# A change to a kernel

A Trainium2 kernel in raw Bass. Each change is traced through the code before it is run; then its result is given, and at the end why.

## The inputs

From the reference program:

~~~python
D_MODEL = 1024
BATCH = 1
SEQ = 512
DEPTH = 2
GRID_W = 64
CTX_LEN = 256
EXPAND = 2
D_INNER = EXPAND * D_MODEL
HG_HEAD_DIM = 128
HG_HEADS = D_INNER // HG_HEAD_DIM
HG_STREAMS = 5
FT_GROUPS = 8
FT_GROUP_DIM = D_INNER // FT_GROUPS
CHUNK = 64
N_MIXERS = 2
N_HGRN = (DEPTH + 1) // 2
N_FOURIER = DEPTH // 2
EPS = 1e-6
DEPTH_2 = 1
N_META = 16
D_RNN = 1024
N_RNN_HEADS = 4
RNN_HEAD_DIM = D_RNN // N_RNN_HEADS
RNN_CONV_WIDTH = 4
RG_LRU_C = 8.0
D_CONV = 1024
CONV_WIDTH = 31
D_FF = 2816
FFN_RESIDUAL_WEIGHT = 0.5
IN_SIZES = (D_RNN, D_RNN, D_CONV, D_CONV, D_MODEL, D_MODEL)
IN_TOTAL = sum(IN_SIZES)
IN_SPLITS = tuple(int(v) for v in np.cumsum(IN_SIZES)[:-1])
_drawn_inputs = setup_inputs
def setup_inputs(seed=0):
    out = dict(first_inputs(seed))
    for name, value in second_inputs(seed + 1).items():
        if name != "x":
            out[name + "_2"] = value
    return out
def setup_inputs(seed=0):
    import zlib
    import numpy as np
    out = dict(_drawn_inputs(seed))
    spreads = {}
    factors = {'ctx': 7.924,
     'c_ctx': 8.0,
     'ada_b': 4.779,
     'norm_g': 3.14,
     'hg_lb_logits': 6.511,
     'hg_norm_g': 4.358,
     'ffn1_norm_2': 6.461,
     'mix_norm_2': 6.388,
     'b_in_2': 9.824,
     'rnn_conv_b_2': 12.127,
     'rg_b_a_2': 61.123,
     'rg_b_x_2': 49.451,
     'conv_dw_b_2': 64.0,
     'conv_ln_g_2': 61.368,
     'conv_ln_b_2': 200.0,
     'conv_b_proj_2': 200.0,
     'ffn2_norm_2': 21.987,
     'final_norm_2': 21.067}
    for name, (base, spread) in spreads.items():
        noise = np.random.default_rng([zlib.crc32(name.encode()), seed]).standard_normal(out[name].shape)
        drawn = base * np.exp(spread * noise) if base else spread * noise
        out[name] = __import__('jax').numpy.asarray(drawn.astype(out[name].dtype))
    for name, factor in factors.items():
        out[name] = (out[name] * factor).astype(out[name].dtype)
    return out
~~~

## The kernel

This version passes the check below. Parts that the changes do not touch are left out, as marked.

~~~python
from contextlib import ExitStack
import numpy as np
import concourse.bass as bass
from concourse import mybir
F32 = mybir.dt.float32
F32R = mybir.dt.float32r
I32 = mybir.dt.int32
ALU = mybir.AluOpType
ACT = mybir.ActivationFunctionType
ds = bass.ds
P = 128
D = 1024
KD = D // P
E = 2048
HEADS = E // P
T = 512
TT = T // P
TC = 256
# ... lines 19 to 23 left out
TM = META + T
# ... lines 25 to 34 left out
_sizes = [("c", 2 * KD), ("ada_b0", 16), ("gate_b", 16), ("ada_b1", 16), ("norm_g0", KD), ("norm_g1", KD),
          ("lb", 2 * 2 * HEADS), ("hg_g", 1), ("final_g", KD), ("ffn1_g", KD), ("mix_g", KD),
          ("b_in", 48), ("rw", RW * KD), ("rb", KD), ("b_a", KD), ("b_x", KD), ("lam", KD),
          ("dw", DW * KD), ("dwb", KD), ("ln_g", KD), ("ln_b", KD), ("cpb", KD), ("ffn2_g", KD),
          ("out_g", KD)]
VEC = {}
_at = 0
for _n, _s in _sizes:
# ... lines 43 to 49 stand in the diff
        self.eng, self.sem, self.base, self.i, self.per, self.n = eng, sem, 0, 0, 0, 0
    def mark(self, instruction):
        instruction.then_inc(self.sem, 1)
        self.n += 1
    def wait(self):
        self.eng.wait_ge(self.sem, self.i * self.per + self.base + self.n)
    def link(self, instruction):
        self.mark(instruction)
        self.wait()
    def enter(self, i, per):
        self.base += self.n
        self.n, self.i, self.per = 0, i, per
    def leave(self, trips):
        assert self.n == self.per, f"{self.sem.name}: {self.n} signals an iteration, not {self.per}"
        self.base += trips * self.per
        self.n, self.i, self.per = 0, 0, 0
# ... lines 66 to 68 left out
    def take(self, name, shape, dt=F32):
        size = int(np.prod(shape[1:])) * 4
        tensor = self.nc.alloc_sbuf_tensor_at(name, shape, dt, offset=self.at)
        self.at += (size + 31) // 32 * 32
        return tensor
# ... lines 74 to 77 left out
def program(nc, wts, ada_in, gate_in, x_in, ctx_in, meta_in, vec_in, mask_in, ident_in, dft_in, chan_in, out):
    nblocks = wts.shape[0]
    with ExitStack() as top:
        def sem(name):
            return top.enter_context(nc.semaphore(name))
        g = Region(nc, (nc.sbuf_base + 63) // 64 * 64)
        w_raw = g.take("w_raw", [P, 2, BLK])
        w_hi = g.take("w_hi", [P, 2, BLK], F32R)
        w_lo = g.take("w_lo", [P, 2, BLK], F32R)
        vec = g.take("vec", [P, NVEC])
        ones_d = g.take("ones_d", [P, P])
        ones_h = g.take("ones_h", [P, P])
# ... lines 90 to 95 stand in the diff
        scale = g.take("scale", [P, 3, KD])
        csil = g.take("csil", [P, KD, 2])
        c_hi = g.take("c_hi", [P, KD, 2], F32R)
        c_lo = g.take("c_lo", [P, KD, 2], F32R)
        lbt = g.take("lbt", [P, 6, 2 * HEADS])
# ... lines 101 to 147 left out
        n2 = {k: b.take(f"n2_{k}", [P, 2 if k == "tmp" else 1, TM]) for k in ("sum", "sq", "tmp")}
        n_hi, n_lo = b.take("n_hi", [P, KD, TM], F32R), b.take("n_lo", [P, KD, TM], F32R)
# ... lines 150 to 154 left out
        a_hi, a_lo = m.take("a_hi", [P, KD, T], F32R), m.take("a_lo", [P, KD, T], F32R)
        gate = m.take("gate", [P, 2, KD, T])
        mk = m.over()
        cv = mk.take("cv", [P, KD, T])
        gvs, ggs = mk.take("gvs", [P, TM]), mk.take("ggs", [P, TM])
        vpad = mk.take("vpad", [P, DW - 1 + TM])
        xpad = mk.take("xpad", [P, 2, RW - 1 + TM + 1])
        xr = mk.take("xr", [P, 2, TM])
# ... lines 163 to 172 stand in the diff
        w_loaded = [sem(f"w_loaded{s}") for s in range(2)]
        hi_ready = [sem(f"hi_ready{s}") for s in range(2)]
        lo_ready = [sem(f"lo_ready{s}") for s in range(2)]
        w_used = [sem(f"w_used{s}") for s in range(2)]
        phase_over = sem("phase_over")
        vec_in_s, x_in_s, xc_in_s, const_in_s, dft_in_s, chan_in_s, x1_in_s, meta_in_s, out_s = [
            sem(n) for n in ("vec_loaded", "x_loaded", "ctx_loaded", "const_loaded", "dft_loaded",
                             "chan_loaded", "x1_loaded", "meta_loaded", "out_stored")]
        ident_in_s = sem("ident_loaded")
        ADA_LOADS = [(ada_raw[0][:, 0:3], 0, 3), (ada_raw[0][:, 3:6], 3, 6), (ada_raw[1][:, 0:3], 6, 9),
                     (ada_raw[1][:, 3:6], 9, 12), (ada_raw[1][:, 6:8], 12, 14), (ada_raw[1][:, 8:10], 14, 16)]
        ada_loaded = [sem(f"ada_loaded{n}") for n in range(len(ADA_LOADS))]
        gate_loaded, gate_used = sem("gate_loaded"), sem("gate_used")
        consts_set = sem("consts_set")
        small = {e: sem(f"small_{e}") for e in ("act", "dve")}
        own_s = {e: sem(f"own_{e}") for e in ("act", "dve")}
        ada_done = sem("ada_done")
        acc_free = sem("acc_free")
        pe_scan, act_scan, dve_scan = sem("pe_scan"), sem("act_scan"), sem("dve_scan")
        PE_SCAN, ACT_SCAN, DVE_SCAN = 18, 7, 11
        gates_ready = sem("gates_ready")
        y_ready, y_hi_ready = sem("y_ready"), sem("y_hi_ready")
        z_taken = sem("z_taken")
        def residual_sems(tag):
            return {k: sem(f"{tag}_{k}") for k in ("res", "sq", "add")}
        def norm_sems(tag):
            return {k: sem(f"{tag}_{k}") for k in ("sum", "mean", "root", "tmp", "hi", "lo")}
        N0, N0C, N1, NFIN, NF1, NMIX, NF2, NOUT = [
            norm_sems(t) for t in ("n0", "n0c", "n1", "nfin", "nf1", "nmix", "nf2", "nout")]
        R0, R0C, RC, RF, RA, RD1, RM, RD2 = [
# ... lines 203 to 214 stand in the diff
            return t[:, j] if isinstance(j, int) else t[:, ds(j, 1)].rearrange("p a n -> p (a n)")
        def rate(j):
            return rgc[:, 6:8].rearrange("p a k -> p (a k)")[:, ds(j, 1)]
        class Stream:
            def __init__(self):
                self.base, self.i, self.per = 0, 0, 0
            def enter(self, i, per):
                self.i, self.per = i, per
            def leave(self, trips):
                self.base += trips * self.per
                self.i = self.per = 0
            def slot(self, k):
                return k % 2, self.i * (self.per // 2) + (self.base // 2 + k // 2)
            def wait_done(self, eng, k):
                s, use = self.slot(k)
                eng.wait_ge(w_used[s], use + 2)
        block = top.enter_context(nc.Block())
        @block.sync
        def _(sp):
# ... lines 234 to 243 left out
        def _(pool):
# ... lines 245 to 251 left out
            pool.wait_ge(w_used[1], 3 * HEADS + 1)
# ... lines 253 to 258 left out
            pool.wait_ge(NOUT["lo"], KD)
# ... lines 260 to 262 left out
        def _(pe):
            st = Stream()
            over = [0]
            def phase_end():
                over[0] += 1
                pe.drain().then_inc(phase_over, 1)
                pe.wait_ge(phase_over, 3 * over[0])
# ... lines 270 to 275 left out
            def take(k):
                s, use = st.slot(k)
                pe.wait_ge(lo_ready[s], use + 2)
                return s
            def tiles(s, outs, xs, ks, start, stop, first=0):
                for n, k in enumerate(ks):
                    c = slice((first + n) * P, (first + n + 1) * P)
                    last = three(outs, w_hi[:, s, c], w_lo[:, s, c], *xs(k),
                                 start=start and n == 0, stop=stop and n == len(ks) - 1)
                return last
            def whole(hi, lo, a=0, b=T):
                return lambda k: ([hi[:, k, a:b]], [lo[:, k, a:b]])
# ... lines 288 to 321 left out
            def as_cut(N, xs):
                def of(k):
                    pe.wait_ge(N["lo"], k + 1)
                    return xs(k)
                return of
            def pe_head(i, j):
                def free(k):
                    pe.wait_ge(acc_free, i * 6 + (k + 1))
                def project(k, part):
# ... lines 331 to 333 left out
                    if part == "a":
                        s = take(k)
                        free(k)
                        xs = whole(h_hi, h_lo)
                        tiles(s, [ps[:, a]], as_cut(N0, xs) if j is None and k == 0 else xs, range(4), True, False)
                    elif part == "b":
                        xs = whole(h_hi, h_lo)
# ... lines 341 to 344 left out
                    elif part == "c":
                        xs = whole(hc_hi, hc_lo, 0, TC)
# ... lines 347 to 359 left out
                def dve(n):
                    pe.wait_ge(dve_scan, j * DVE_SCAN + n)
# ... lines 362 to 424 left out
                def norm():
# ... lines 426 to 434 left out
                project(4, "b"); output(); project(5, "ada"); norm()
            st.enter(0, 6)
            pe_head(0, None)
            st.leave(1)
            with pe.Fori(0, HEADS - 1) as j:
                st.enter(j, 6)
                pe_head(j + 1, j)
            st.leave(HEADS - 1)
# ... lines 443 to 449 stand in the diff
                        o = bank2(2 * a) if n == TM else [ps[:, 2 * a]]
# ... lines 451 to 457 stand in the diff
            residual(RC, KD // 2, 2, whole(y_hi, y_lo), T)
            mean(N1, T, n1["sum"][:, 0])
            pe.wait_ge(N1["lo"], KD)
            pe.wait_ge(dft_split["dve"], 2)
            phase_end()
            def pe_group(i, j):
                def project(k):
# ... lines 465 to 468 left out
                    tiles(s, [ps[:, k % 2]], whole(g_hi, g_lo), range(8), True, True).then_inc(w_used[s], 1)
# ... lines 470 to 507 left out
            residual(RF, KD // 2, 2, whole(y_hi, y_lo), T)
            mean(NFIN, T, n1["sum"][:, 0])
            phase_end()
            mean(NF1, TM, n2["sum"][:, 0])
            def feed_forward(tags, N, last_tag, n):
                inner = halved(n_hi, n_lo) if n == TM else whole(n_hi, n_lo, META, TM)
# ... lines 514 to 529 stand in the diff
            feed_forward(("f1a", "f1b", "f1c"), NF1, RD1, TM)
            mean(NMIX, TM, n2["sum"][:, 0])
            pe.wait_ge(NMIX["lo"], KD)
            phase_end()
            with pe.Fori(0, KD // 2) as i:
                st.enter(i, 14)
                for k in range(12):
                    s = take(k)
                    pe.wait_ge(mx_acc, i * 14 + (k + 1 if k else 2))
                    if k < 6:
                        tiles(s, bank2(2 * (k % 2)), halved(n_hi, n_lo), range(KD), True, True
                              ).then_inc(w_used[s], 1)
                    else:
                        tiles(s, [ps[:, 2 * (k % 2)]], whole(n_hi, n_lo, META, TM), range(KD), True, True
                              ).then_inc(w_used[s], 1)
                for k in (12, 13):
                    s = take(k)
                    if k == 12:
                        pe.wait_ge(mx_dve, i * 12 + 4)
                    pe.wait_ge(mx_acc, i * 14 + (k + 1))
                    for m_ in range(2):
                        last = tiles(s, bank2((4 if k == 12 else 0) + 2 * m_), halved(xr_hi, xr_lo),
# ... lines 552 to 574 stand in the diff
            mean(NOUT, T, n2["sum"][:, 0])
        @block.scalar
        def _(act):
            st = Stream()
            over = [0]
            own = Own(act, own_s["act"])
            run = nc.scalar.activation
            def phase_end():
                over[0] += 1
                act.drain().then_inc(phase_over, 1)
                act.wait_ge(phase_over, 3 * over[0])
            def cut(k):
                s, use = st.slot(k)
                act.wait_ge(w_loaded[s], use * 16 + 16)
                act.wait_ge(w_used[s], use + 1)
                run(w_hi[:, s], w_raw[:, s], ACT.Copy).then_inc(hi_ready[s], 1)
            def after(k):
                st.wait_done(act, k)
                cut(k + 2)
            def root(N, acc, rt_):
                act.wait_ge(N["mean"], 1)
                run(rt_, acc, ACT.Sqrt, bias=eps[:]).then_inc(N["root"], 1)
            def norm_hi(N, hi, tmp, shift):
                for k in range(KD):
                    act.wait_ge(N["tmp"], k + 1)
                    run(hi(k), tmp(k), ACT.Identity, bias=shift(k)).then_inc(N["hi"], 1)
            def squares(R, src, sq):
                for k in range(KD):
                    if k:
                        act.wait_ge(R["add"], k)
                    run(sq, src(k), ACT.Square).then_inc(R["sq"], 1)
            def square_one(R, m_, src, sq, credit):
                act.wait_ge(R["res"], m_ + (1 + credit))
                act.wait_ge(R["add"], m_ + 2)
                run(sq, src, ACT.Square).then_inc(R["sq"], 1)
# ... lines 610 to 617 stand in the diff
            act.wait_ge(small["act"], 1)
            run(c_hi[:], csil[:], ACT.Copy).then_inc(small["act"], 1)
            act.wait_ge(consts_set, 2)
            run(lbt[:, 1:3], lbt[:, 1:3], ACT.Exp).then_inc(small["act"], 1)
            act.wait_ge(consts_set, 3)
            run(rgc[:, 1], rgc[:, 0], ACT.Exp, scale=-1.0).then_inc(small["act"], 1)
# ... lines 624 to 635 left out
            def act_head(i, j, f):
                def pe(n):
                    act.wait_ge(pe_scan, j * PE_SCAN + n)
                def dve(n):
                    act.wait_ge(dve_scan, j * DVE_SCAN + n)
                def stage(k):
# ... lines 642 to 645 left out
                    if k == 0:
                        if j is not None:
                            pe(2)
                        run(q_st[:], a, ACT.Silu).then_inc(acc_free, 1)
# ... lines 650 to 654 left out
                    elif k == 3:
# ... lines 656 to 658 left out
                        run(v_st[:, 0:TC], c[:, 0:TC], ACT.Copy).then_inc(acc_free, 1)
                    elif k == 4:
                        if j is not None:
                            act.wait_ge(z_taken, j + 1)
                        run(z_st[:], a, ACT.Silu).then_inc(acc_free, 1)
                    else:
                        run(row(ada1, i), c[:, 0:2], ACT.Identity, bias=col("ada_b1", i))
                        run(row(gates, i), c[:, 2:4], ACT.Identity, bias=col("gate_b", i)).then_inc(acc_free, 1)
                def copy(n, dst, src):
                    if j is not None:
                        pe(n)
                        run(dst, src, ACT.Copy).then_inc(act_scan, 1)
                def squares_of_output():
                    if j is not None:
                        pe(17)
                        run(osq[:], ps[:, 7], ACT.Square).then_inc(act_scan, 1)
# ... lines 675 to 710 left out
            def residual(R, trips, nb, src, sq, sums, ahead=True):
                def one(i):
                    for a in range(2):
                        for q in range(nb):
                            if ahead or not isinstance(i, int):
                                after(a * nb + q)
                        if sums:
                            square_one(R, i * 2 + a, src(i * 2 + a), sq, 2)
                if ahead:
                    with act.Fori(0, trips) as i:
                        st.enter(i, 2 * nb)
                        one(i)
                    st.leave(trips)
                else:
                    with act.Fori(0, trips - 1) as i:
                        st.enter(i, 2 * nb)
                        one(i)
                    st.leave(trips - 1)
                    one_last = trips - 1
                    for a in range(2):
                        if sums:
                            square_one(R, one_last * 2 + a, src(one_last * 2 + a), sq, 2)
# ... lines 733 to 741 left out
            def act_group(i, j):
                def pe(n):
                    act.wait_ge(pe_ft, j * 5 + n)
                def dve(n):
                    act.wait_ge(dve_ft, j * 8 + (n + 1))
                def stage(k):
# ... lines 748 to 756 left out
                    else:
                        run(zf_st[:, k - 2], ps[:, k % 2], ACT.Silu).then_inc(ft_acc, 1)
                def hi(n, dst, src):
                    if j is not None:
                        pe(n)
                        run(dst, src, ACT.Copy).then_inc(act_ft, 1)
                def tail(m_):
# ... lines 764 to 766 left out
                    run(o_sb[:], ps[:, 5 + 2 * m_, 0:256], ACT.Copy).then_inc(act_ft, 1)
                    dve(5 + 2 * m_)
                    run(row(y_hi, j * 2 + m_), yg[:], ACT.Copy).then_inc(act_ft, 1)
# ... lines 770 to 796 left out
            act.wait_ge(NFIN["sum"], 1)
            root(NFIN, ps[:, 6], n1["sq"][:, 0])
            phase_end()
            for k in range(KD):
                act.wait_ge(RA["res"], k + 1)
                if k:
                    act.wait_ge(RA["add"], k)
                run(n2["sq"][:, 0], hb[:, k], ACT.Square).then_inc(RA["sq"], 1)
            def block_norm(N, n):
                act.wait_ge(N["sum"], 1)
                if n == TM:
                    root(N, ps[:, 6:8, 0:HALF], halves(n2["sq"][:, 0]))
                    norm_hi(N, lambda k: n_hi[:, k], lambda k: n2["tmp"][:, k % 2], lambda k: zero[:])
                else:
                    root(N, ps[:, 6], n2["sq"][:, 0, 0:T])
                    norm_hi(N, lambda k: n_hi[:, k, META:TM], lambda k: n2["tmp"][:, k % 2, 0:T],
                            lambda k: zero[:])
# ... lines 814 to 829 stand in the diff
                    residual(last_R if final else RP[tag], KD // 2, 1,
                             lambda m_: row(hb, m_)[:, c0:TM], n2["sq"][:, 0, 0:n], final,
                             not (final and last))
            block_norm(NF1, TM)
            feed_forward(("f1a", "f1b", "f1c"), RD1, TM, False)
            block_norm(NMIX, TM)
# ... lines 836 to 842 stand in the diff
                    acc = ps[:, b0:b0 + 2, 0:HALF] if n == TM else ps[:, b0]
                    run(halves(dst) if n == TM else dst, acc, func, bias=bias).then_inc(mx_acc, 1)
                def b_in(kind, a):
                    return col("b_in", i * 2 + (kind * KD + a))
                def dve(n):
                    act.wait_ge(mx_dve, i * 12 + n)
                for a in range(2):
                    after(a)
                    out_of(a, xpad[:, a, RW - 1:RW - 1 + TM], ACT.Identity, b_in(0, a))
                after(2)
                for a in range(2):
                    dve(1 + a)
                    run(xr_hi[:, a], xr[:, a], ACT.Copy).then_inc(mx_act, 1)
# ... lines 856 to 870 left out
                after(12)
                for a in range(2):
                    last = run(halves(rr[:, a]), ps[:, 4 + 2 * a:6 + 2 * a, 0:HALF], ACT.Sigmoid,
                               bias=col("b_a", i * 2 + a))
                last.then_inc(mx_acc, 1)
                after(13)
                for a in range(2):
                    last = run(halves(ii[:, a]), ps[:, 2 * a:2 * a + 2, 0:HALF], ACT.Sigmoid,
# ... lines 879 to 916 stand in the diff
            block_norm(NF2, T)
            feed_forward(("f2a", "f2b", "f2c"), RD2, T, True)
            act.wait_ge(NOUT["sum"], 1)
            root(NOUT, ps[:, 6], n2["sq"][:, 0, 0:T])
        @block.vector
        def _(dve):
# ... lines 923 to 926 left out
            tt, ts, stt = v.tensor_tensor, v.tensor_scalar, v.scalar_tensor_tensor
            def phase_end():
                over[0] += 1
                dve.drain().then_inc(phase_over, 1)
                dve.wait_ge(phase_over, 3 * over[0])
            def cut(k):
                s, use = st.slot(k)
                dve.wait_ge(hi_ready[s], use + 1)
                tt(w_lo[:, s], w_raw[:, s], w_hi[:, s].bitcast(F32), ALU.subtract).then_inc(lo_ready[s], 1)
            def after(k):
                cut(k + 2)
            def sum_squares(R, n, acc, sq):
                for k in range(n):
                    dve.wait_ge(R["sq"], k + 1)
                    if k:
                        dve.wait_ge(R["add"], k)
                        tt(acc, acc, sq, ALU.add).then_inc(R["add"], 1)
                    else:
                        v.tensor_copy(acc, sq).then_inc(R["add"], 1)
            def norm_apply(N, src, gain, shift, tmp, rt_, hi, lo):
                dve.wait_ge(N["root"], 1)
                own.link(v.reciprocal(rt_, rt_))
                for k in range(KD + 1):
                    if k < KD:
                        if k > 1:
                            dve.wait_ge(N["lo"], k - 1)
                        stt(tmp(k), src(k), gain(k), rt_, ALU.mult, ALU.mult).then_inc(N["tmp"], 1)
                    if k:
                        dve.wait_ge(N["hi"], k)
                        stt(lo(k - 1), tmp(k - 1), shift(k - 1), hi(k - 1).bitcast(F32), ALU.add, ALU.subtract
                            ).then_inc(N["lo"], 1)
            def open_sums(R, acc, sq):
                v.memset(acc, 0.0).then_inc(R["add"], 1)
                v.memset(sq, 0.0).then_inc(R["sq"], 1)
            def add_square(R, m_, acc, sq):
                dve.wait_ge(R["sq"], m_ + 1)
                dve.wait_ge(R["add"], m_ + 1)
                tt(acc, acc, sq, ALU.add).then_inc(R["add"], 1)
            def close_sums(R, N, acc, sq):
                dve.wait_ge(R["sq"], KD + 1)
                dve.wait_ge(R["add"], KD + 1)
                tt(acc, acc, sq, ALU.add).then_inc(N["sum"], 1)
            for s in range(2):
                dve.sem_inc(lo_ready[s], 1)
# ... lines 971 to 983 stand in the diff
            own.link(tt(lbt[:, 0], lb[:, 0], lb[:, 1], ALU.max))
            tt(lbt[:, 1:3], lb, lbt[:, 0:1].broadcast_to([P, 2, 2 * HEADS]), ALU.subtract).then_inc(consts_set, 1)
            lam = vec[:, VEC["lam"]:VEC["lam"] + KD]
            own.link(ts(rgc[:, 0], lam, -1.0, None, ALU.mult))
            tt(rgc[:, 0], rgc[:, 0], lam, ALU.max).then_inc(consts_set, 1)
            dve.wait_ge(small["act"], 2)
            tt(c_lo[:], csil[:], c_hi[:].bitcast(F32), ALU.subtract).then_inc(consts_set, 1)
# ... lines 991 to 1011 left out
            dve.sem_inc(N0["sum"], 1)
            sum_squares(R0C, KD, st_sum[:, 1, 0:TC], st_sq[:, 0:TC])
            dve.wait_ge(R0C["add"], KD)
            dve.sem_inc(N0C["sum"], 1)
# ... lines 1016 to 1035 left out
            def dve_head(i, j, f):
# ... lines 1037 to 1087 left out
                def passed(g_):
# ... lines 1089 to 1091 left out
                    for x, n in enumerate(range(2 * g_, min(2 * g_ + 2, 5))):
                        if n == 0:
                            own.mark(v.tensor_copy(states[:, 0], acc[:, 0:2]))
                        else:
                            if x or g_ == 0:
                                own.wait()
                            for d in range(2):
                                tile_ = ORDER[d][n]
# ... lines 1100 to 1167 left out
            def residual(R, trips, nb, out_row, factor, n, sums, N=None, ahead=True):
                if sums:
                    open_sums(R, *sums)
                def one(i, cuts):
                    for a in range(2):
                        for q in range(nb):
                            if cuts:
                                after(a * nb + q)
                        st.wait_done(dve, a * nb + nb - 1)
                        r_ = out_row(i * 2 + a)
                        acc = ps[:, 2 * a:2 * a + 2, 0:HALF] if n == TM else ps[:, 2 * a]
                        r_ = halves(r_) if n == TM else r_
                        stt(r_, acc, factor(i * 2 + a), r_, ALU.mult, ALU.add).then_inc(R["res"], 1)
                        if sums:
                            add_square(R, i * 2 + a, *sums)
                n_loop = trips if ahead else trips - 1
                with dve.Fori(0, n_loop) as i:
                    st.enter(i, 2 * nb)
                    one(i, True)
                st.leave(n_loop)
                if not ahead:
                    st.enter(0, 2 * nb)
                    one(trips - 1, False)
                    st.leave(1)
                if sums:
                    close_sums(R, N, *sums)
# ... lines 1194 to 1207 left out
            def dve_group(i, j):
                def lo(n, dst, src, hi):
                    if j is not None:
                        dve.wait_ge(act_ft, j * 8 + n)
                        tt(dst, src, hi.bitcast(F32), ALU.subtract).then_inc(dve_ft, 1)
# ... lines 1213 to 1215 left out
                def mirror(m_):
# ... lines 1217 to 1219 left out
                    dve.wait_ge(act_ft, j * 8 + (5 + 2 * m_))
# ... lines 1221 to 1224 left out
                    dve.wait_ge(dve_ft, j * 8 + (5 + 2 * m_))
                    tt(yg[:], yf[:], zf_st[:, m_], ALU.mult).then_inc(dve_ft, 1)
                    dve.wait_ge(act_ft, j * 8 + (6 + 2 * m_))
# ... lines 1228 to 1255 left out
            for k in range(KD):
                stt(hb[:, k, META:TM], x1[:, k], col("final_g", k), n1["sq"][:, 0], ALU.mult, ALU.mult
                    ).then_inc(RA["res"], 1)
            sum_squares(RA, KD, n2["sum"][:, 0], n2["sq"][:, 0])
            dve.wait_ge(RA["add"], KD)
            dve.sem_inc(NF1["sum"], 1)
            def block_norm(N, name, n):
                c0 = TM - n
                norm_apply(N, lambda k: hb[:, k, c0:TM], lambda k: col(name, k), lambda k: zero[:],
                           lambda k: n2["tmp"][:, k % 2, 0:n], n2["sq"][:, 0, 0:n],
                           lambda k: n_hi[:, k, c0:TM], lambda k: n_lo[:, k, c0:TM])
# ... lines 1267 to 1284 stand in the diff
                    final = tag == tags[-1]
                    sums = (n2["sum"][:, 0, 0:n], n2["sq"][:, 0, 0:n]) if final else None
                    residual(last_R if final else RP[tag], KD // 2, 1, lambda m_: row(hb, m_)[:, c0:TM],
                             lambda m_: 0.5, n, sums, N, not (final and last))
            block_norm(NF1, "ffn1_g", TM)
            feed_forward(("f1a", "f1b", "f1c"), RD1, NMIX, TM, False)
# ... lines 1291 to 1294 left out
            with dve.Fori(0, KD // 2) as i:
                st.enter(i, 14)
                own.enter(i, PER["mix"])
                def staged(k):
                    dve.wait_ge(mx_acc, i * 14 + (k + 3))
                def mine(n):
                    dve.wait_ge(mx_dve, i * 12 + n)
                def actv(n):
                    dve.wait_ge(mx_act, i * 8 + n)
# ... lines 1304 to 1311 left out
                def product(a):
                    staged(3 + 2 * a)
                    tt(vpad[:, DW - 1:DW - 1 + TM], gvs[:], ggs[:], ALU.mult).then_inc(mx_dve, 1)
# ... lines 1315 to 1317 left out
                for a in range(2):
                    staged(a)
                    for t in range(RW):
# ... lines 1321 to 1326 left out
                        else:
                            stt(xr[:, a], src, w_, xr[:, a], ALU.mult, ALU.add).then_inc(mx_dve, 1)
                after(2)
                for a in range(2):
                    actv(1 + a)
                    tt(xr_lo[:, a], xr[:, a], xr_hi[:, a].bitcast(F32), ALU.subtract).then_inc(mx_dve, 1)
# ... lines 1333 to 1342 left out
                product(1)
                taps = [(1, t) for t in range(DW)]
                for k, count in ((9, 6), (10, 7), (11, 7), (12, 6), (13, 5)):
                    after(k)
                    for _ in range(count):
# ... lines 1348 to 1358 stand in the diff
                    own.link(v.tensor_tensor_scan(pp[:, a], rr[:, a], ii[:, a], 0.0, ALU.mult, ALU.add))
                    tt(yst[:, a], yst[:, a], pp[:, a, META:TM], ALU.mult).then_inc(mx_dve, 1)
                for a in range(2):
                    actv(7 + a)
                    tt(row(a_lo, i * 2 + a), yst[:, a], row(a_hi, i * 2 + a).bitcast(F32), ALU.subtract
                       ).then_inc(mx_dve, 1)
# ... lines 1365 to 1411 stand in the diff
            block_norm(NF2, "ffn2_g", T)
            feed_forward(("f2a", "f2b", "f2c"), RD2, NOUT, T, True)
            dve.wait_ge(NOUT["root"], 1)
            own.link(v.reciprocal(n2["sq"][:, 0, 0:T], n2["sq"][:, 0, 0:T]))
            for k in range(KD):
                stt(fin[:, k], hb[:, k, META:TM], col("out_g", k), n2["sq"][:, 0, 0:T], ALU.mult, ALU.mult
                    ).then_inc(NOUT["lo"], 1)
def _cols(a):
    return np.asarray(a).reshape(-1, P).T
def _blocks(w, ks=None):
    w = np.asarray(w)
    k, m = w.shape[0] // P, w.shape[1] // P
    tiles = w.reshape(k, P, m, P).transpose(2, 1, 0, 3)
# ... lines 1425 to 1432 left out
def _stream(i):
# ... lines 1434 to 1460 left out
        w = np.asarray(i[name][0]).reshape(4, 2, P, 2, P).transpose(0, 2, 3, 1, 4).reshape(4, P, 4 * P)
        heads.append(np.concatenate([w, np.zeros_like(w)], axis=2))
    for n in range(KD // 2):
        a, b = 2 * n, 2 * n + 1
# ... lines 1465 to 1472 stand in the diff
def _ada(i):
    a0, a1 = _blocks(i["ada_w"][0])[0], _blocks(i["ada_w"][1])[0]
    return np.ascontiguousarray(a0[:16]), np.concatenate([a0[16:], a1[16:]])
def _vectors(i):
    c = np.stack([_cols(i["c"][0]), _cols(i["c_ctx"])], axis=2).reshape(P, 2 * KD)
# ... lines 1478 to 1502 left out
    return masks, np.eye(P, dtype=np.float32), np.ascontiguousarray(seq), np.ascontiguousarray(chan)
# ... lines 1504 to 1520 left out
~~~

## The check

Each version is built for the chip and then run in the instruction-level simulator with its race detector on. The run must end, and the outputs must be finite and agree with the reference within bounds. A version can fail by a data race, a semaphore race, a deadlock, NaN or inf, wrong values, a read of memory that it has not written, or a refusal by the build. The simulator fills memory that was never written with NaN and refuses most reads of bytes that still belong to an earlier tile.

## Change 1, to the kernel above

~~~diff
--- before.py
+++ after.py
@@ -43,7 +43,7 @@
     VEC[_n] = _at
     _at += _s
 NVEC = _at
-PER = {"head": 25, "mix": 80}
+PER = {"head": 25, "mix": 72}
 ORDER = ((0, 1, 2, 3, 4), (1, 0, 5, 4, 3))
 class Own:
     def __init__(self, eng, sem):
@@ -90,6 +90,7 @@
         ident = g.take("ident", [P, P])
         eps = g.take("eps", [P, 1])
         zero = g.take("zero", [P, 1])
+        tiny = g.take("tiny", [P, 1])
         ada0 = g.take("ada0", [P, 16, 2])
         ada1 = g.take("ada1", [P, 16, 2])
         gates = g.take("gates", [P, 16, 2])
@@ -163,10 +164,10 @@
         xr_hi, xr_lo = mk.take("xr_hi", [P, 2, TM], F32R), mk.take("xr_lo", [P, 2, TM], F32R)
         yst = mk.take("yst", [P, 2, T])
         rr, ii = mk.take("rr", [P, 2, TM]), mk.take("ii", [P, 2, TM])
-        pp, dd = mk.take("pp", [P, 2, TM]), n2["tmp"][:, 0]
+        pp = mk.take("pp", [P, 2, TM])
         m = m.over()
         mg_hi, mg_lo = m.take("mg_hi", [P, KD, T], F32R), m.take("mg_lo", [P, KD, T], F32R)
-        mt = m.take("mt", [P, 2, T])
+        mt, centred_sq = m.take("mt", [P, 2, T]), m.take("centred_sq", [P, KD, T])
         m = b.over()
         fin = m.take("fin", [P, KD, T])
         ps = top.enter_context(nc.psum_tensor("ps", [P, 8, T], F32))
@@ -203,12 +204,16 @@
             residual_sems(t) for t in ("r0", "r0c", "rc", "rf", "ra", "rd1", "rm", "rd2")]
         ft_acc, pe_ft, act_ft, dve_ft = sem("ft_acc"), sem("pe_ft"), sem("act_ft"), sem("dve_ft")
         dft_split = {e: sem(f"dft_split_{e}") for e in ("act", "dve")}
-        ffn = {t: {k: sem(f"{t}_{k}") for k in ("gate", "up", "hi", "lo")}
-               for t in ("f1a", "f1b", "f1c", "f2a", "f2b", "f2c")}
+        ffn = {}
+        for f_ in ("f1", "f2"):
+            sems = {k: sem(f"{f_}_{k}") for k in ("gate", "up", "hi", "lo")}
+            ffn |= {f"{f_}{c}": (sems, n_ * 8) for n_, c in enumerate("abc")}
         RP = {t: {"res": sem(f"{t}_res")} for t in ("f1a", "f1b", "f2a", "f2b")}
         mx_acc, mx_act, mx_dve = sem("mx_acc"), sem("mx_act"), sem("mx_dve")
         ln_pe, ln_act, ln_dve = sem("ln_pe"), sem("ln_act"), sem("ln_dve")
-        mg_dve, mg_act = sem("mg_dve"), sem("mg_act")
+        ln_norm, ln_silu, ln_hi, ln_lo = [sem(f"ln_{n}") for n in ("norm", "silu", "hi", "lo")]
+        YA = {"res": sem("projection_read")}
+        mg_sum, mg_hi_s, mg_lo_s = sem("mg_sum"), sem("mg_hi_done"), sem("mg_lo_done")
         def col(name, j, n=1):
             return vec[:, ds(VEC[name] + j, n)]
         def row(t, j):
@@ -443,7 +448,7 @@
             pe_head(None, HEADS - 1)
             pe.wait_ge(dve_scan, HEADS * DVE_SCAN)
             phase_end()
-            def residual(R, trips, nb, xs, n, nk=KD):
+            def residual(R, trips, nb, xs, n, nk=KD, done=0):
                 with pe.Fori(0, trips) as i:
                     st.enter(i, 2 * nb)
                     for a in range(2):
@@ -451,7 +456,7 @@
                         for q in range(nb):
                             s = take(a * nb + q)
                             if q == 0:
-                                pe.wait_ge(R["res"], i * 2 + (a + 1))
+                                pe.wait_ge(R["res"], i * 2 + (done + a + 1))
                             tiles(s, o, xs, range(q * KD, q * KD + nk), q == 0, q == nb - 1
                                   ).then_inc(w_used[s], 1)
                 st.leave(trips)
@@ -514,16 +519,16 @@
                 xs = as_cut(N, inner)
                 hs = halved(hid_hi, hid_lo) if n == TM else whole(hid_hi, hid_lo, META, TM)
                 for tag, count in zip(tags, FF_GROUPS):
-                    S = ffn[tag]
+                    S, before = ffn[tag]
                     with pe.Fori(0, count) as i:
                         st.enter(i, 2)
                         for k, reader in ((0, "gate"), (1, "up")):
                             s = take(k)
-                            pe.wait_ge(S[reader], i + 1)
+                            pe.wait_ge(S[reader], i + (before + 1))
                             o = bank2(2 * k) if n == TM else [ps[:, 2 * k]]
                             tiles(s, o, xs if k == 0 else inner, range(KD), True, True).then_inc(w_used[s], 1)
                     st.leave(count)
-                    pe.wait_ge(S["lo"], count + 1)
+                    pe.wait_ge(S["lo"], before + count + 1)
                     R = RP.get(tag, last_tag)
                     residual(R, KD // 2, 1, hs, n, count)
                     pe.wait_ge(R["res"], KD + 2)
@@ -552,23 +557,21 @@
                                      range(2), True, True, 2 * m_)
                     last.then_inc(w_used[s], 1)
             st.leave(KD // 2)
-            phase_end()
-            pe.wait_ge(ln_dve, 1)
-            nc.tensor.matmul(ps[:, 6], ones_d[:], n2["sum"][:, 0, 0:T], start=True, stop=True).then_inc(ln_pe, 1)
-            pe.wait_ge(ln_dve, 1 + KD + 1)
-            nc.tensor.matmul(ps[:, 7], ones_d[:], n2["sum"][:, 0, 0:T], start=True, stop=True).then_inc(ln_pe, 1)
-            pe.wait_ge(ln_dve, 2 + 3 * KD)
-            phase_end()
-            with pe.Fori(0, KD) as i:
-                st.enter(i, 2)
-                s = take(0)
-                pe.wait_ge(mg_dve, i * 3 + 1)
-                tiles(s, [ps[:, 0]], whole(a_hi, a_lo), range(KD), True, True).then_inc(w_used[s], 1)
-                s = take(1)
-                tiles(s, [ps[:, 2]], whole(n_hi, n_lo), range(KD), True, True).then_inc(w_used[s], 1)
-            st.leave(KD)
-            pe.wait_ge(mg_dve, KD * 3 + 1)
-            residual(RM, KD // 2, 1, whole(mg_hi, mg_lo), T)
+            pe.wait_ge(mx_dve, (KD // 2 - 1) * 12 + 7)
+            pe.wait_ge(mx_acc, KD // 2 * 14 + 1)
+            for k in range(KD):
+                last = nc.tensor.matmul(ps[:, 6], ones_d[:], cv[:, k], start=k == 0, stop=k == KD - 1)
+            last.then_inc(ln_pe, 1)
+            phase_end()
+            residual(YA, 2, 1, whole(a_hi, a_lo), T)
+            for k in range(KD):
+                pe.wait_ge(ln_act, k + 1)
+                last = nc.tensor.matmul(ps[:, 7], ones_d[:], centred_sq[:, k], start=k == 0, stop=k == KD - 1)
+            last.then_inc(ln_pe, 1)
+            residual(YA, 2, 1, whole(a_hi, a_lo), T, done=4)
+            residual(YA, KD // 2, 1, as_cut({"lo": ln_lo}, whole(n_hi, n_lo)), T, done=8)
+            pe.wait_ge(YA["res"], 2 * KD + 2)
+            residual(RM, KD // 2, 1, as_cut({"lo": mg_lo_s}, whole(mg_hi, mg_lo)), T)
             mean(NF2, T, n2["sum"][:, 0])
             phase_end()
             feed_forward(("f2a", "f2b", "f2c"), NF2, RD2, T)
@@ -610,8 +613,8 @@
             for sem_ in (acc_free, ft_acc, mx_acc):
                 act.sem_inc(sem_, 2)
             act.sem_inc(act_scan, ACT_SCAN)
-            for tag in ffn:
-                act.sem_inc(ffn[tag]["gate"], 1)
+            for tag in ("f1a", "f2a"):
+                act.sem_inc(ffn[tag][0]["gate"], 1)
             act.wait_ge(vec_in_s, 16)
             run(csil[:], vec[:, VEC["c"]:VEC["c"] + 2 * KD].rearrange("p (k n) -> p k n", n=2), ACT.Silu
                 ).then_inc(small["act"], 1)
@@ -814,16 +817,16 @@
             def feed_forward(tags, last_R, n, last):
                 c0 = TM - n
                 for tag, count in zip(tags, FF_GROUPS):
-                    S = ffn[tag]
+                    S, before = ffn[tag]
                     with act.Fori(0, count) as i:
                         st.enter(i, 2)
                         after(0)
                         acc = ps[:, 0:2, 0:HALF] if n == TM else ps[:, 0]
                         dst = halves(sg[:]) if n == TM else sg[:, 0:n]
-                        act.wait_ge(S["up"], i + 1)
+                        act.wait_ge(S["up"], i + (before + 1))
                         run(dst, acc, ACT.Silu).then_inc(S["gate"], 1)
                         after(1)
-                        act.wait_ge(S["up"], i + 2)
+                        act.wait_ge(S["up"], i + (before + 2))
                         run(row(hid_hi, i)[:, c0:TM], hid[:, 0:n], ACT.Copy).then_inc(S["hi"], 1)
                     st.leave(count)
                     final = tag == tags[-1]
@@ -836,7 +839,7 @@
             phase_end()
             with act.Fori(0, KD // 2) as i:
                 st.enter(i, 14)
-                own.enter(i, 2)
+                own.enter(i, 4)
                 def out_of(k, dst, func, bias):
                     n = TM if k < 6 else T
                     b0 = 2 * (k % 2)
@@ -879,38 +882,48 @@
                                bias=col("b_x", i * 2 + a))
                 last.then_inc(mx_acc, 1)
                 act.wait_ge(mx_acc, i * 14 + 16)
+                dve(6)
                 for a in range(2):
                     own.link(run(pp[:, a], rr[:, a], ACT.Tanh, scale=rate(i * 2 + (KD + a))))
-                    run(rr[:, a], rr[:, a], ACT.Exp, scale=rate(i * 2 + a)).then_inc(mx_act, 1)
+                    own.link(run(rr[:, a], rr[:, a], ACT.Exp, scale=rate(i * 2 + a)))
+                    run((gvs, ggs)[a][:], rr[:, a], ACT.Square).then_inc(mx_act, 1)
                 for a in range(2):
                     dve(7 + a)
-                    run(pp[:, a], pp[:, a], ACT.Sqrt).then_inc(mx_act, 1)
+                    run(pp[:, a], pp[:, a], ACT.Sqrt, bias=tiny[:]).then_inc(mx_act, 1)
                 for a in range(2):
                     dve(9 + a)
                     run(row(a_hi, i * 2 + a), yst[:, a], ACT.Copy).then_inc(mx_act, 1)
             st.leave(KD // 2)
             own.leave(KD // 2)
             phase_end()
-            act.wait_ge(ln_pe, 1)
-            for k in range(KD):
-                act.wait_ge(ln_dve, 2 + k)
-                run(n2["sq"][:, 0, 0:T], cv[:, k], ACT.Square).then_inc(ln_act, 1)
-            act.wait_ge(ln_dve, 2 + KD)
+            with act.Fori(0, 2) as i:
+                st.enter(i, 2)
+                for a in range(2):
+                    after(a)
+                    for n in (2 * a, 2 * a + 1):
+                        act.wait_ge(ln_dve, i * 4 + (n + 1))
+                        run(row(centred_sq, i * 4 + n), row(cv, i * 4 + n), ACT.Square).then_inc(ln_act, 1)
+            st.leave(2)
             act.wait_ge(ln_pe, 2)
             run(n2["sq"][:, 0, 0:T], ps[:, 7], ACT.Sqrt, bias=eps[:]).then_inc(ln_act, 1)
-            for k in range(KD):
-                act.wait_ge(ln_dve, 3 + KD + 2 * k)
-                run(cv[:, k], cv[:, k], ACT.Silu, bias=col("ln_b", k)).then_inc(ln_act, 1)
-                act.wait_ge(ln_act, KD + 2 + 2 * k)
-                run(n_hi[:, k, 0:T], cv[:, k], ACT.Copy).then_inc(ln_act, 1)
-            phase_end()
-            with act.Fori(0, KD) as i:
+            with act.Fori(0, 2) as i:
                 st.enter(i, 2)
-                after(0)
-                after(1)
-                act.wait_ge(mg_dve, i * 3 + 3)
-                run(row(mg_hi, i), mt[:, 0], ACT.Copy).then_inc(mg_act, 1)
-            st.leave(KD)
+                for a in range(2):
+                    after(a)
+                    for n in (2 * a, 2 * a + 1):
+                        act.wait_ge(ln_norm, i * 4 + (n + 1))
+                        run(row(cv, i * 4 + n), row(cv, i * 4 + n), ACT.Silu, bias=col("ln_b", i * 4 + n)
+                            ).then_inc(ln_silu, 1)
+                        act.wait_ge(ln_silu, i * 4 + (n + 1))
+                        run(row(n_hi, i * 4 + n)[:, 0:T], row(cv, i * 4 + n), ACT.Copy).then_inc(ln_hi, 1)
+            st.leave(2)
+            with act.Fori(0, KD // 2) as i:
+                st.enter(i, 2)
+                for a in range(2):
+                    after(a)
+                    act.wait_ge(mg_sum, i * 2 + (a + 1))
+                    run(row(mg_hi, i * 2 + a), mt[:, a], ACT.Copy).then_inc(mg_hi_s, 1)
+            st.leave(KD // 2)
             residual(RM, KD // 2, 1, lambda m_: row(hb, m_)[:, META:TM], n2["sq"][:, 0, 0:T], True)
             act.wait_ge(NF2["sum"], 1)
             phase_end()
@@ -971,13 +984,14 @@
             for R in (RC, RF, RM, RD1, RD2, *RP.values()):
                 dve.sem_inc(R["res"], 2)
             dve.sem_inc(dve_ft, 1)
-            dve.sem_inc(mg_dve, 1)
-            for tag in ffn:
-                dve.sem_inc(ffn[tag]["up"], 1)
-                dve.sem_inc(ffn[tag]["lo"], 1)
+            dve.sem_inc(YA["res"], 2)
+            for tag in ("f1a", "f2a"):
+                dve.sem_inc(ffn[tag][0]["up"], 1)
+                dve.sem_inc(ffn[tag][0]["lo"], 1)
             v.memset(ones_d[:], 1.0 / D)
             v.memset(ones_h[:], 1.0 / P)
             v.memset(eps[:], EPS)
+            v.memset(tiny[:], 2.0 ** -100)
             v.memset(zero[:], 0.0).then_inc(consts_set, 1)
             dve.wait_ge(vec_in_s, 16)
             lb = vec[:, VEC["lb"]:VEC["lb"] + 4 * HEADS].rearrange("p (n c) -> p n c", n=2)
@@ -1267,18 +1281,18 @@
             def feed_forward(tags, last_R, N, n, last):
                 c0 = TM - n
                 for tag, count in zip(tags, FF_GROUPS):
-                    S = ffn[tag]
+                    S, before = ffn[tag]
                     with dve.Fori(0, count) as i:
                         st.enter(i, 2)
                         after(0)
                         after(1)
                         st.wait_done(dve, 1)
-                        dve.wait_ge(S["gate"], i + 2)
-                        dve.wait_ge(S["lo"], i + 1)
+                        dve.wait_ge(S["gate"], i + (before + 2))
+                        dve.wait_ge(S["lo"], i + (before + 1))
                         acc = ps[:, 2:4, 0:HALF] if n == TM else ps[:, 2]
                         a, b_ = (halves(hid[:]), halves(sg[:])) if n == TM else (hid[:, 0:n], sg[:, 0:n])
                         tt(a, acc, b_, ALU.mult).then_inc(S["up"], 1)
-                        dve.wait_ge(S["hi"], i + 1)
+                        dve.wait_ge(S["hi"], i + (before + 1))
                         tt(row(hid_lo, i)[:, c0:TM], hid[:, 0:n], row(hid_hi, i)[:, c0:TM].bitcast(F32),
                            ALU.subtract).then_inc(S["lo"], 1)
                     st.leave(count)
@@ -1348,11 +1362,8 @@
                         tap(*taps.pop(0))
                 for a in range(2):
                     actv(3 + a)
-                    own.mark(tt(ii[:, a], ii[:, a], xr[:, a], ALU.mult))
-                    own.link(ts(dd[:], pp[:, a], 1.0, None, ALU.add))
-                    own.link(v.reciprocal(dd[:], dd[:]))
-                    own.link(stt(pp[:, a], pp[:, a], 2.0, dd[:], ALU.mult, ALU.mult))
-                    ts(pp[:, a], pp[:, a], 2.0 ** -100, None, ALU.max).then_inc(mx_dve, 1)
+                    tt(ii[:, a], ii[:, a], xr[:, a], ALU.mult)
+                    stt(pp[:, a], (gvs, ggs)[a][:], 1.0, pp[:, a], ALU.add, ALU.mult).then_inc(mx_dve, 1)
                 for a in range(2):
                     actv(5 + a)
                     own.link(tt(ii[:, a], ii[:, a], pp[:, a], ALU.mult))
@@ -1365,47 +1376,48 @@
             st.leave(KD // 2)
             own.leave(KD // 2)
             phase_end()
-            lsum, lsq = n2["sum"][:, 0, 0:T], n2["sq"][:, 0, 0:T]
-            for k in range(KD):
-                if k == 0:
-                    own.link(v.tensor_copy(lsum, cv[:, 0]))
-                elif k < KD - 1:
-                    own.link(tt(lsum, lsum, cv[:, k], ALU.add))
-                else:
-                    tt(lsum, lsum, cv[:, k], ALU.add).then_inc(ln_dve, 1)
+            lroot = n2["sq"][:, 0, 0:T]
+            def gated(i, a, done):
+                m_ = i * 2 + (a + done)
+                after(a)
+                st.wait_done(dve, a)
+                tt(row(gate[:, 0], m_), ps[:, 2 * a], row(gate[:, 0], m_), ALU.mult).then_inc(YA["res"], 1)
             dve.wait_ge(ln_pe, 1)
-            for k in range(KD):
-                tt(cv[:, k], cv[:, k], ps[:, 6], ALU.subtract).then_inc(ln_dve, 1)
-                dve.wait_ge(ln_act, k + 1)
-                if k == 0:
-                    own.link(v.tensor_copy(lsum, lsq))
-                elif k < KD - 1:
-                    own.link(tt(lsum, lsum, lsq, ALU.add))
-                else:
-                    tt(lsum, lsum, lsq, ALU.add).then_inc(ln_dve, 1)
+            with dve.Fori(0, 2) as i:
+                st.enter(i, 2)
+                for a in range(2):
+                    for n in (2 * a, 2 * a + 1):
+                        tile_ = row(cv, i * 4 + n)
+                        tt(tile_, tile_, ps[:, 6], ALU.subtract).then_inc(ln_dve, 1)
+                    gated(i, a, 0)
+            st.leave(2)
             dve.wait_ge(ln_act, KD + 1)
-            own.link(v.reciprocal(lsq, lsq))
-            for k in range(KD):
-                stt(cv[:, k], cv[:, k], col("ln_g", k), lsq, ALU.mult, ALU.mult).then_inc(ln_dve, 1)
-                dve.wait_ge(ln_act, KD + 3 + 2 * k)
-                tt(n_lo[:, k, 0:T], cv[:, k], n_hi[:, k, 0:T].bitcast(F32), ALU.subtract).then_inc(ln_dve, 1)
-            phase_end()
-            with dve.Fori(0, KD) as i:
+            own.link(v.reciprocal(lroot, lroot))
+            with dve.Fori(0, 2) as i:
                 st.enter(i, 2)
-                own.enter(i, 1)
-                after(0)
-                after(1)
-                st.wait_done(dve, 0)
-                dve.wait_ge(mg_dve, i * 3 + 1)
-                own.mark(tt(mt[:, 0], ps[:, 0], row(gate[:, 0], i), ALU.mult))
-                st.wait_done(dve, 1)
-                stt(mt[:, 1], ps[:, 2], col("cpb", i), row(gate[:, 1], i), ALU.add, ALU.mult).then_inc(mg_dve, 1)
-                dve.wait_ge(mg_dve, i * 3 + 2)
-                tt(mt[:, 0], mt[:, 0], mt[:, 1], ALU.add).then_inc(mg_dve, 1)
-                dve.wait_ge(mg_act, i + 1)
-                tt(row(mg_lo, i), mt[:, 0], row(mg_hi, i).bitcast(F32), ALU.subtract).then_inc(mg_dve, 1)
-            st.leave(KD)
-            own.leave(KD)
+                for a in range(2):
+                    gated(i, a, 4)
+                    for n in (2 * a, 2 * a + 1):
+                        stt(row(cv, i * 4 + n), row(cv, i * 4 + n), col("ln_g", i * 4 + n), lroot,
+                            ALU.mult, ALU.mult).then_inc(ln_norm, 1)
+                    for n in (2 * a, 2 * a + 1):
+                        dve.wait_ge(ln_hi, i * 4 + (n + 1))
+                        tt(row(n_lo, i * 4 + n)[:, 0:T], row(cv, i * 4 + n),
+                           row(n_hi, i * 4 + n)[:, 0:T].bitcast(F32), ALU.subtract).then_inc(ln_lo, 1)
+            st.leave(2)
+            with dve.Fori(0, KD // 2) as i:
+                st.enter(i, 2)
+                for a in range(2):
+                    m_ = i * 2 + a
+                    after(a)
+                    st.wait_done(dve, a)
+                    stt(mt[:, a], ps[:, 2 * a], col("cpb", m_), row(gate[:, 1], m_), ALU.add, ALU.mult
+                        ).then_inc(YA["res"], 1)
+                    dve.wait_ge(YA["res"], i * 2 + (a + KD + 3))
+                    tt(mt[:, a], mt[:, a], row(gate[:, 0], m_), ALU.add).then_inc(mg_sum, 1)
+                    dve.wait_ge(mg_hi_s, m_ + 1)
+                    tt(row(mg_lo, m_), mt[:, a], row(mg_hi, m_).bitcast(F32), ALU.subtract).then_inc(mg_lo_s, 1)
+            st.leave(KD // 2)
             residual(RM, KD // 2, 1, lambda m_: row(hb, m_)[:, META:TM], lambda m_: 1.0, T,
                      (n2["sum"][:, 0, 0:T], n2["sq"][:, 0, 0:T]), NF2)
             phase_end()
@@ -1465,8 +1477,7 @@
         out += [wi[0, a], wi[0, b], wi[2, a], wi[3, a], wi[2, b], wi[3, b], wi[1, a], wi[1, b],
                 wi[4, a], wi[5, a], wi[4, b], wi[5, b], heads[0][n], heads[1][n]]
     rn, cp = _blocks(i["rnn_w_proj_2"][0])[0], _blocks(i["conv_w_proj_2"][0])[0]
-    for m in range(KD):
-        out += [rn[m], cp[m]]
+    out += [*rn, *cp]
     out += list(_blocks(i["w_out_2"][0])[0])
     out += feed_forward("ffn2")
     return np.stack(out)
~~~

### Trace

1. Hunks in order.
- `PER["mix"]` 80 to 72.
- New `tiny` [P,1] in region `g`.
- `dd` removed; `centred_sq` [P,KD,T] taken after `mt` in the overlay `m.over()`.
- `ffn` semaphores shared per f1/f2 with offsets 0, 8, 16; new `ln_norm/silu/hi/lo`, `YA`, `mg_sum/hi/lo`.
- PE `residual` gains `done`; PE `feed_forward` waits gain `before`.
- PE: mean of `cv` into `ps[:, 6]` before the barrier, variance into `ps[:, 7]`, three `YA` loops on banks 0 and 2, one barrier removed.
- ACT: credits, offsets, `own.enter(i, 4)`, `dve(6)`, Square into `gvs/ggs`, Sqrt with `tiny`, three new loops.
- DVE: credits, memset of `tiny`, offsets, shorter gate formula, three new loops.
- Host: weights ordered all `rn`, then all `cp`.

2. Own counts. DVE loses one mark and three links per `a`: 8, and 80 − 8 = 72. ACT has two links per `a`: 4. Both asserts hold. Barriers: each engine goes from two `phase_end()` in this stretch to one, so `3 * over[0]` stays aligned.

3. Shared `ffn` semaphores. D_FF = 2816 = 22 tiles; `FF_GROUPS` is left out. Offsets 0, 8, 16 need the first two groups to be 8; a block holds KD = 8 tiles and `residual` uses `nk=count`, so count ≤ 8. With 8, 8, 6: after group a, `gate`, `up`, `lo` stand at 9 and `hi` at 8; group b trip 0 waits `gate` ≥ 9, `hi` ≥ 9; the last PE wait is `lo` ≥ 16 + 6 + 1 = 23 = 1 + 22. Consistent under that split.

4. Formula. With t = tanh(u) and a = exp(−u·…), the old value 2t/(1+t) equals 1 − e^(−2u), so a² = e^(−2u). New: (1 + a²)·t = (1+a²)(1−a²)/(1+a²) = 1 − a², since tanh u = (1 − e^(−2u))/(1 + e^(−2u)). Same value; t ≥ 0 and `tiny` keeps the root's argument positive. `tiny` is memset before the `consts_set` increment, like `eps`.

5. `gvs/ggs` reuse. The ACT Square overwrites what `product(a)` reads. `mx_dve` per trip: `xr` 1, 2; `xr_lo` 3, 4; products 5, 6; `pp` 7, 8; `yst` 9, 10; `a_lo` 11, 12. `dve(6)` waits for `product(1)`: closed. Next trip ACT rewrites `gvs`; it has passed `dve(7 + a)`, incremented by the `stt` that reads them. Closed there too. The Square reads `rr` after `own.link` on Exp. `mx_act` keeps 8 a trip.

6. `ii`. `tt(ii[:, a], ii[:, a], xr[:, a])` has lost `own.mark`. Its next reader is `own.link(tt(ii[:, a], ii[:, a], pp[:, a]))` after `actv(5 + a)`; ACT gives 5 + a after `dve(7 + a)`, incremented by the `stt` following the unmarked `tt` on the same queue. The Trainium skill, "PSUM — Partial Sum Buffer", states the VectorE queue is strict FIFO and engine-attached increments fire on completion. The old code hung the same kind of cover on `ts(...).then_inc`, but the closing line is that round trip through `mx_dve` and `mx_act`.

7. PE mean. Question: is `cv` finished when PE reads it? Waits: `mx_dve` ≥ 3·12 + 7 = 43, the first `stt(pp...)` of the last trip, issued after all 6+7+7+6+5 = 31 taps. The body of `tap` is left out; the taps precede that increment in the DVE queue, and the link count (72) fits a link per tap. Bank 6: slot 12 writes banks 4–7, read by the Sigmoids into `rr`. `mx_acc` starts at 2; stage k of trip i gives i·14 + k + 3, so k = 12, i = 3 gives 57 = 4·14 + 1. That wait frees bank 6. ACT's `ii` Sigmoids read banks 0–3 only. The matmul is fp32 with N = 512, the form the old mean used.

8. Overlay. `centred_sq` shares bytes with `mk`, where `cv` is first and is still live. Per partition: `cv` 8·512·4 = 16384 B at offset 0. The second overlay: `mg_hi` 0–16384, `mg_lo` 16384–32768, `mt` 32768–36864, `centred_sq` 36864–53248, if `over()` restarts at the same base (its body is left out). `centred_sq` misses `cv` and is written after the barrier. Size of `mk`, TM = 528: 16384 + 4224 + `vpad` 2240 + `xpad` 4256 + three `xr` 12672 + `yst` 4096 + `rr`, `ii`, `pp` 12672 = 56544 > 53248. No growth.

9. `mg_hi` over `cv`, with the barrier gone. ACT writes `mg_hi` row 0 after `mg_sum` ≥ 1, which DVE gives in its third loop after `st.wait_done`; PE's first tile there waited `ln_lo` ≥ k + 1 up to 8 through `as_cut`, so every DVE read of `cv` is complete. ACT's own reads of `cv` fed `ln_hi`, waited by those. PE's read of `cv` ended before the barrier. Ordered.

10. `YA["res"]`, credit 2. PE waits i·2 + done + a + 1: block m (0..15) waits m + 1. Bank 2a was last read by DVE for block m − 2, whose increment gives 2 + (m − 1) = m + 1. Exact. DVE third loop: after block 8 + m_ the count is m_ + 11; the wait is i·2 + a + 8 + 3 = m_ + 11. Final 18 = 2·KD + 2. Stream blocks: 4 + 4 + 8 = 16 on all three engines, matching `[*rn, *cp]`; `gated` rows are 0–3 then 4–7.

11. Deadlock walk. First loops: DVE subtracts rows 0, 1 (`ln_dve` 1, 2), then `gated(0,0)` needs `hi_ready` from ACT's `after(0)`, which needs PE block 0; free. ACT squares rows 0, 1; DVE goes on to rows 2, 3. PE ends block 3, then waits `ln_act` 1..8; row 7 needs DVE past `gated(1,0)`, needing block 2. Free. Second loops: ACT `after(0)` waits block 4 (cut earlier), DVE `gated` follows, `ln_norm` 1, 2, then `ln_hi` 1, 2 from ACT, which has passed `after(0)`. Last trip: `ln_norm` 7, 8 follow block 7. Third: PE block 8 needs `ln_lo` 8, reachable; ACT `after(a)`, DVE `after(a)`, `mg_sum`, `mg_hi_s` chain forward.

12. Remaining hazards. DVE reads bank 6 while PE writes 0, 2; PE writes bank 7 and ACT reads it after `ln_pe` 2. The later `mean(NF2)` follows `YA` 18. `stt` on `cv` after ACT's Square: `ln_act` ≥ 9 covers it. `n_lo` reads `cv` after `ln_hi`, which follows `ln_silu`. `mt[:, a]` is rewritten two rows later: ACT's read is covered by `mg_hi_s`; DVE's own `mg_lo` read is covered by the `YA` wait of the row between, and `gate[:, 0]` rows are covered by the later `YA` wait. `n_hi[:, 0:T]` is overwritten after the barrier. `open_sums(RM)` memsets `n2["sq"]`, last read as `lroot` before `ln_norm` 8, which reaches DVE through `ln_hi` 8. In `residual(RM)`, PE waits `mg_lo_s` per tile. Each new semaphore has one incrementing engine.

13. Weighing. No certain fault was found. Open point: the unseen `FF_GROUPS`. The riskiest new access is `mg_hi` over `cv`, closed by `act.wait_ge(mg_sum, ...)` behind `ln_lo` 8. The version is expected to pass.

Verdict before the run: it passes the check (chance of passing: 66 in 100).

### Result

The version passed the check.

## Why change 1 passed

A near version failed with a data race:

~~~text
PsumBankConflict: PSUM bank conflict (core 0): PE WRITE(ps) and the earlier DVE READ(ps) both use PSUM bank 0, partitions 0-31, and nothing orders them: the earlier instruction is DVE instruction #2076 and engine PE is only synchronized with DVE instructions through #2075.
[cut]
~~~

From that version to this one:

~~~diff
--- before.py
+++ after.py
@@ -571,4 +571,5 @@
             residual(YA, 2, 1, whole(a_hi, a_lo), T, done=4)
             residual(YA, KD // 2, 1, as_cut({"lo": ln_lo}, whole(n_hi, n_lo)), T, done=8)
+            pe.wait_ge(YA["res"], 2 * KD + 2)
             residual(RM, KD // 2, 1, as_cut({"lo": mg_lo_s}, whole(mg_hi, mg_lo)), T)
             mean(NF2, T, n2["sum"][:, 0])
~~~

The tightest place is the hand-over of PSUM banks 0 and 2 from the third `YA` loop to `residual(RM, ...)`, after `pe.wait_ge(mg_dve, KD * 3 + 1)` was removed. `RM["res"]` has a credit of 2, so its first two waits (1 and 2) pass at once.

The other guards stop short. `as_cut` on `mg_lo_s` waits for 1 at tile k = 0, which DVE gives on row 0; PE's last `YA` block waited for 16, given on row 5; `take(0)` waits for the `cut` that DVE runs in `after(0)` just before row 6. PE's first matmul into `ps[:, 0]` would then be ordered only behind that `cut`, while DVE still reads bank 0 for row 6 in `stt(mt[:, a], ps[:, 2 * a], col("cpb", m_), ...)`.

`pe.wait_ge(YA["res"], 2 * KD + 2)` closes it: credit 2 plus 16 increments is 18, all bank reads done. Row 6 gives 17, row 7 gives 18.

Without that line the near version reported PE WRITE against DVE READ #2076 on bank 0, with PE synchronized only through #2075; this fits the read of row 6, which directly follows that `cut`.

The rule: two engines on one bank and quadrant need a semaphore between them. The message and the Trainium skill, "PSUM — Partial Sum Buffer", agree; the skill says the chip raises a collision error and returns wrong data (not run on a chip).

The trace in hindsight. The forecast was right, but the tightest point was only brushed. Step 10 counted "Final 18 = 2·KD + 2" without saying that this wait frees banks 0 and 2 for `RM`.

Step 12 gives `residual(RM)` only "PE waits `mg_lo_s` per tile", which the near version shows does not guard bank 0. Step 13 named `mg_hi` over `cv` as riskiest instead.

Steps 3, 7 and 8 rested on left-out lines (`FF_GROUPS`, `tap`, `over()`, `META`). The pass settles, for the simulator only, the group offsets, the unmarked `ii` write and the `mt[:, a]` rewrite.

To carry over. When a wait or barrier between two matmul loops that share PSUM banks but use different "bank free" semaphores is removed, check that the second loop's first write waits for the first loop's last reads; a fresh semaphore's starting credit lets it through.
